# Layer B attention: early staging of the first three head pairs in spent key buffers, direct split of the last two pairs, and a shifted query-projection schedule

A Trainium2 kernel in raw Bass, reviewed for correctness before it was run.

## The reference

~~~python
import math
import jax, jax.numpy as jnp
from jax import lax
import numpy as np
D_MODEL = 1024
BATCH = 1
SEQ = 1024
DEPTH = 2
CHUNK = 64
N_A = DEPTH // 2
N_B = DEPTH - N_A
HEAD_DIM = 64
H_A = D_MODEL // HEAD_DIM
D_ATT = H_A * HEAD_DIM
Q_BLOCK = 128
H_B = D_MODEL // HEAD_DIM
KV_B = 4
GROUP_B = H_B // KV_B
WINDOW = 128
N_WIN_CHUNKS = WINDOW // CHUNK
D_FF = 2816
CONV_W = 3
EPS = 1e-6
NEG = -1e30
kernel_name = "yoco_fox_swa_sink_convffn_adaln"
def _rmsnorm(x, g):
    xf = x.astype(jnp.float32)
    y = xf * lax.rsqrt(jnp.mean(xf * xf, axis=-1, keepdims=True) + EPS)
    return (y * g.astype(jnp.float32)).astype(x.dtype)
def _modulate(x, g, shift, scale):
    return _rmsnorm(x, g) * (1.0 + scale[:, None, :]) + shift[:, None, :]
def _alibi_slopes(n_heads):
    return jnp.exp2(-8.0 * (jnp.arange(n_heads, dtype=jnp.float32) + 1.0) / n_heads)
def _forgetting_attention(h, w_in, b_f, w_o):
    B, S, _ = h.shape
    proj = h @ w_in
    q = proj[..., :D_ATT].reshape(B, S, H_A, HEAD_DIM)
    k = proj[..., D_ATT:2 * D_ATT].reshape(B, S, H_A, HEAD_DIM)
    v = proj[..., 2 * D_ATT:3 * D_ATT].reshape(B, S, H_A, HEAD_DIM)
    logf = jax.nn.log_sigmoid((proj[..., 3 * D_ATT:] + b_f).astype(jnp.float32))
    F = jnp.cumsum(logf, axis=1)
    F_k = F.transpose(0, 2, 1)
    nb = S // Q_BLOCK
    qb = q.reshape(B, nb, Q_BLOCK, H_A, HEAD_DIM).transpose(1, 0, 2, 3, 4)
    Fb = F.reshape(B, nb, Q_BLOCK, H_A).transpose(1, 0, 3, 2)
    kpos = jnp.arange(S)
    scale = 1.0 / math.sqrt(HEAD_DIM)
    def block(args):
        qi, Fi, i = args
        s = jnp.einsum('bqhd,bkhd->bhqk', qi, k).astype(jnp.float32) * scale
        s = s + Fi[..., None] - F_k[:, :, None, :]
        qpos = i * Q_BLOCK + jnp.arange(Q_BLOCK)
        s = jnp.where(kpos[None, :] <= qpos[:, None], s, NEG)
        p = jax.nn.softmax(s, axis=-1).astype(v.dtype)
        return jnp.einsum('bhqk,bkhd->bqhd', p, v)
    o = lax.map(block, (qb, Fb, jnp.arange(nb)))
    o = o.transpose(1, 0, 2, 3, 4).reshape(B, S, D_ATT)
    return o @ w_o
def _band(t):
    B, S, G, Dh = t.shape
    nc = S // CHUNK
    prev = jnp.pad(t[:, :S - CHUNK], ((0, 0), (CHUNK, 0), (0, 0), (0, 0)))
    cur = t.reshape(B, nc, CHUNK, G, Dh)
    prev = prev.reshape(B, nc, CHUNK, G, Dh)
    return jnp.concatenate([prev, cur], axis=2)
def _shared_kv(x, c_act, g, ada_w, ada_b, w_kv):
    B, S, _ = x.shape
    mod = c_act @ ada_w + ada_b
    shift, scale = jnp.split(mod, 2, axis=-1)
    h = _modulate(x, g, shift, scale)
    kv = h @ w_kv
    k = kv[..., :KV_B * HEAD_DIM].reshape(B, S, KV_B, HEAD_DIM)
    v = kv[..., KV_B * HEAD_DIM:].reshape(B, S, KV_B, HEAD_DIM)
    return _band(k), _band(v)
def _swa_sinks(h, w_q, sinks, w_o, k_band, v_band):
    B, S, _ = h.shape
    nc = S // CHUNK
    q = (h @ w_q).reshape(B, nc, CHUNK, KV_B, GROUP_B, HEAD_DIM)
    s = jnp.einsum('bnqgrd,bnkgd->bngrqk', q, k_band).astype(jnp.float32) / math.sqrt(HEAD_DIM)
    qi = jnp.arange(CHUNK)
    kj = jnp.arange(N_WIN_CHUNKS * CHUNK)
    dist = jnp.abs(qi[:, None] + CHUNK - kj[None, :]).astype(jnp.float32)
    slopes = _alibi_slopes(H_B).reshape(KV_B, GROUP_B)
    s = s - slopes[None, None, :, :, None, None] * dist[None, None, None, None]
    valid = (jnp.arange(nc)[:, None] > 0) | (kj[None, :] >= CHUNK)
    s = jnp.where(valid[None, :, None, None, None, :], s, NEG)
    sink = sinks.astype(jnp.float32).reshape(KV_B, GROUP_B)[None, None, :, :, None, None]
    m = jnp.maximum(jnp.max(s, axis=-1, keepdims=True), sink)
    e = jnp.exp(s - m)
    denom = jnp.sum(e, axis=-1, keepdims=True) + jnp.exp(sink - m)
    p = (e / denom).astype(v_band.dtype)
    o = jnp.einsum('bngrqk,bnkgd->bnqgrd', p, v_band).reshape(B, S, H_B * HEAD_DIM)
    return o @ w_o
def _conv_ffn(h, w_up, conv_w, conv_b, w_down):
    S = h.shape[1]
    u = h @ w_up
    up = jnp.pad(u, ((0, 0), (CONV_W - 1, 0), (0, 0)))
    conv = conv_b + sum(conv_w[j] * up[:, j:j + S] for j in range(CONV_W))
    gate, val = jnp.split(conv, 2, axis=-1)
    return (jax.nn.silu(gate) * val) @ w_down
def setup_inputs(seed: int = 0) -> dict:
    key = jax.random.key(seed)
    ks = jax.random.split(key, 24)
    D = D_MODEL
    nrm = jax.random.normal
    f32 = jnp.float32
    return {
        "x": nrm(ks[0], (BATCH, SEQ, D), f32),
        "c": nrm(ks[1], (BATCH, D), f32),
        "ada_w": nrm(ks[2], (DEPTH, D, 6 * D), f32) * (0.5 * D ** -0.5),
        "ada_b": nrm(ks[3], (DEPTH, 6 * D), f32) * 0.02,
        "norm1_g": 1.0 + 0.02 * nrm(ks[4], (DEPTH, D), f32),
        "norm2_g": 1.0 + 0.02 * nrm(ks[5], (DEPTH, D), f32),
        "a_w_in": nrm(ks[6], (N_A, D, 3 * D_ATT + H_A), f32) * D ** -0.5,
        "a_b_f": 2.0 + 0.5 * nrm(ks[7], (N_A, H_A), f32),
        "a_w_o": nrm(ks[8], (N_A, D_ATT, D), f32) * D_ATT ** -0.5,
        "kv_ada_w": nrm(ks[9], (D, 2 * D), f32) * (0.5 * D ** -0.5),
        "kv_ada_b": nrm(ks[10], (2 * D,), f32) * 0.02,
        "kv_norm_g": 1.0 + 0.02 * nrm(ks[11], (D,), f32),
        "kv_w": nrm(ks[12], (D, 2 * KV_B * HEAD_DIM), f32) * D ** -0.5,
        "b_w_q": nrm(ks[13], (N_B, D, H_B * HEAD_DIM), f32) * D ** -0.5,
        "b_sinks": nrm(ks[14], (N_B, H_B), f32),
        "b_w_o": nrm(ks[15], (N_B, H_B * HEAD_DIM, D), f32) * (H_B * HEAD_DIM) ** -0.5,
        "ffn_w_up": nrm(ks[16], (DEPTH, D, 2 * D_FF), f32) * D ** -0.5,
        "ffn_conv_w": nrm(ks[17], (DEPTH, CONV_W, 2 * D_FF), f32) * CONV_W ** -0.5,
        "ffn_conv_b": nrm(ks[18], (DEPTH, 2 * D_FF), f32) * 0.02,
        "ffn_w_down": nrm(ks[19], (DEPTH, D_FF, D), f32) * D_FF ** -0.5,
        "final_g": 1.0 + 0.02 * nrm(ks[20], (D,), f32),
    }
def reference(x, c, ada_w, ada_b, norm1_g, norm2_g, a_w_in, a_b_f, a_w_o,
              kv_ada_w, kv_ada_b, kv_norm_g, kv_w, b_w_q, b_sinks, b_w_o,
              ffn_w_up, ffn_conv_w, ffn_conv_b, ffn_w_down, final_g):
    c_act = jax.nn.silu(c)
    k_band = v_band = None
    for l in range(DEPTH):
        mod = c_act @ ada_w[l] + ada_b[l]
        sh1, sc1, g1, sh2, sc2, g2 = jnp.split(mod, 6, axis=-1)
        if l == N_A:
            k_band, v_band = _shared_kv(x, c_act, kv_norm_g, kv_ada_w, kv_ada_b, kv_w)
        h = _modulate(x, norm1_g[l], sh1, sc1)
        if l < N_A:
            y = _forgetting_attention(h, a_w_in[l], a_b_f[l], a_w_o[l])
        else:
            j = l - N_A
            y = _swa_sinks(h, b_w_q[j], b_sinks[j], b_w_o[j], k_band, v_band)
        x = x + g1[:, None, :] * y
        h = _modulate(x, norm2_g[l], sh2, sc2)
        x = x + g2[:, None, :] * _conv_ffn(h, ffn_w_up[l], ffn_conv_w[l], ffn_conv_b[l], ffn_w_down[l])
    return _rmsnorm(x, final_g)
_drawn_inputs = setup_inputs
def setup_inputs(seed=0):
    import zlib
    import numpy as np
    out = dict(_drawn_inputs(seed))
    spreads = {}
    factors = {'norm1_g': 8.0,
     'norm2_g': 6.618,
     'kv_ada_b': 8.0,
     'kv_norm_g': 8.0,
     'b_sinks': 4.38,
     'ffn_conv_b': 7.198,
     'final_g': 2.937}
    for name, (base, spread) in spreads.items():
        noise = np.random.default_rng([zlib.crc32(name.encode()), seed]).standard_normal(out[name].shape)
        drawn = base * np.exp(spread * noise) if base else spread * noise
        out[name] = __import__('jax').numpy.asarray(drawn.astype(out[name].dtype))
    for name, factor in factors.items():
        out[name] = (out[name] * factor).astype(out[name].dtype)
    return out
~~~

## The kernel before

This version passed the check below.

Parts that the change does not touch are left out, as marked.

~~~python
from contextlib import ExitStack
import numpy as np
import concourse.bass as bass
from concourse import mybir
F32 = mybir.dt.float32
F32R = mybir.dt.float32r
ALU = mybir.AluOpType
ACT = mybir.ActivationFunctionType
P = 128
D = 1024
S = 1024
HALF = 512
KT = D // P
HD = 64
NH = D // HD
KV = 4
CH = 64
FF = 2816
FT = FF // P
NG = 4
EPS = 1e-6
NEG = -1e30
QSCALE = 1.0 / 8.0
W_ATT_A = 0
W_OUT_A = W_ATT_A + 6 * NG
W_FFN = [W_OUT_A + 8, 0]
W_KV = W_FFN[0] + 3 * FT
W_Q_B = W_KV + 4
W_OUT_B = W_Q_B + 8
W_FFN[1] = W_OUT_B + 8
W_TILES = W_FFN[1] + 3 * FT
RAW = 2
SPL = 3
M_SH1, M_SC1, M_G1, M_SH2, M_SC2, M_G2 = (8 * i for i in range(6))
M_L1 = 48
M_KV = 96
G_N1, G_N2, G_KV, G_FIN = 0, 16, 32, 40
TASKS = [(0, kb) for kb in range(4)] + [(1, kb) for kb in range(8)]
NT = len(TASKS)
LAG = 3
NP = 4
MAXIMA = [(i, 0) for i in range(8)] + [(i, 1) for i in range(4, 8)]
NM = len(MAXIMA)
MAX_V = [0, 0, 0, 3, 3, 3, 3, 0]
MAX_K = (1, 4, 7)
MAX_T = [2, 1, 1, 1, 1, 1, 1, 2, 2, 0, 0, 0]
V_EARLY = 3
V_TASK = 4 * NT - V_EARLY
PREFACE = 16
FILL = [2] * 16 + [1] * 24 + [2] * 4
FILL_FIRST = [1] * 40 + [2] * 4
PAIR_LOADS = {27: (0, 1, 2), 28: (3, 4), 30: (5,), 33: (6,)}
PAIR_SPLITS = {28: (0,), 29: (1,), 30: (2,), 31: (3,), 32: (4,), 33: (5,)}
OUT_BESIDE = {30: (0,), 31: (1,), 32: (2,), 33: (3,), 34: (4, 5)}
PAIRS_BEHIND = [6, 7]
OUT_BEHIND = [6]
LOAD_6 = 34
X_EARLY = {28: 0, 30: 1}
ADA_EARLY = 27
CB_EARLY = 34
ROWS_EARLY = (38, 40, 43, 45)
OUT_A_BESIDE = {25: (0,), 28: (1,), 31: (2,), 34: (3,), 37: (4,), 40: (5,), 44: (6,)}
PAIRS = FT
NORMAL = 2
PRODUCTS = [("A11", "B11", 3), ("A12", "B21", 0), ("S1", "T1", 1), ("S2", "T2", 3), ("S4", "B22", 1),
            ("A22", "T4", 2), ("S3", "T3", 3)]
T_AT = {"T1": 0, "T3": 1, "T2": 2, "T4": 3}
BLOCKS = 4 * NORMAL + 9 * (PAIRS - NORMAL) + 4
AHEAD = 2
# ... lines 70 to 94 left out
LAST = 6
# ... lines 96 to 99 left out
SUM_OUT, SUM_DOWN = 3, 2
SUM_NEXT = {1: 3, 2: 4, 3: 3}
# ... lines 102 to 126 left out
def program(nc, x_t, c_row, ada_t, mod_b, gains, w_stream, w_f, b_f, sinks, conv, ident, mask,
            stair, alibi, out_t):
    ctx = ExitStack()
    with ctx:
        base = (nc.sbuf_base + 63) // 64 * 64
        K_ = 1024
        def at(name, shape, dt, kb):
            return nc.alloc_sbuf_tensor_at(name, shape, dt, offset=base + int(kb * K_))
        def sem(name):
            return ctx.enter_context(nc.semaphore(name))
        H = at("H", [P, KT, 2, S], F32R, 0)
# ... lines 138 to 140 left out
        X = at("X", [P, KT, S], F32, 64)
        w_raw = at("w_raw", [P, RAW, 1024], F32, 96)
        w_spl = at("w_spl", [P, SPL, 2, 1024], F32R, 104)
        QS = [at(f"QS{i}", [P, 2, S], F32R, kb) for i, kb in enumerate((64, 80))]
        QM = [at(f"QM{i}", [P, 2, S], F32R, kb) for i, kb in enumerate((72, 88))]
        KS = [at(f"KS{i}", [P, 2, S], F32R, kb) for i, kb in enumerate((128, 144))]
        KL = [at(f"KL{i}", [P, 2, S], F32R, kb) for i, kb in enumerate((136, 152))]
        V = at("V", [P, KT, 2, 6, HD], F32R, 160)
        negF = at("negF", [P, 2, S], F32, 184)
        PH = [at(f"PH{i}", [P, HALF], F32R, 192 + 2 * i) for i in range(NP)]
        PF = [at(f"PF{i}", [P, HALF], F32, 200 + 2 * i) for i in range(NP)]
        PL = [at(f"PL{i}", [P, HALF], F32R, 200 + 2 * i) for i in range(NP)]
# ... lines 153 to 173 left out
        Y = at("Y", [P, KT, S], F32, 0)
# ... lines 175 to 177 left out
        TB = at("TB", [P, 4, 2, 4, HALF], F32R, 128)
# ... lines 179 to 190 left out
        PAD = CH
        KSB = at("KSB", [P, KV, PAD + S], F32R, 128)
        KLB = at("KLB", [P, KV, PAD + S], F32R, 145)
        VB = at("VB", [P, 8, KV, 2, HD], F32R, 162)
        VBs = at("VBs", [P, 8, KV, 2, HD], F32R, 64)
        QB = at("QB", [P, 2, S // CH, 2, CH], F32R, 80)
        PB = [at(f"PB{i}", [P, 4, P], F32, kb) for i, kb in enumerate((178, 180, 196))]
        PTB = [at(f"PTB{i}", [P, 2, 512], F32R, kb) for i, kb in enumerate((182, 200))]
# ... lines 199 to 201 left out
        CB = 215.5
# ... lines 203 to 226 left out
        BK = [ctx.enter_context(nc.psum_tensor(f"bank{i}", [P, 4, HALF], F32)) for i in range(2)]
        def bank(i, lo=0, hi=HALF):
            return BK[i // 4][:, i % 4, lo:hi]
        def pair(i):
            return BK[i // 4][:, i % 4:i % 4 + 2, :].rearrange("p a b -> p (a b)")
        PV_BANK, PJ_BANK = 6, 7
        dO = nc.dram_tensor("scratch_o", [8, P, S], F32).ap()
        dX = nc.dram_tensor("scratch_x", [KT, P, S], F32).ap()
        dF = nc.dram_tensor("scratch_f", [16, S], F32).ap()
        dC = nc.dram_tensor("scratch_c", [1, D], F32).ap()
# ... lines 237 to 284 left out
        p_hi = sem("p_hi")
        p_lo = sem("p_lo")
        pv_ps = sem("pv_ps")
        o_ln = sem("o_ln")
        o_rec = sem("o_rec")
        o_add = sem("o_add")
        o_out = [sem(f"o_out{i}") for i in range(2)]
        o_outB = [[sem(f"o_outB{i}{e}") for e in range(2)] for i in range(2)]
        o_in = [sem(f"o_in{k}") for k in range(KT)]
        o_hi = sem("o_hi")
        o_lo = sem("o_lo")
        wo_ps = sem("wo_ps")
        wo_ev = sem("wo_ev")
        up_ps = sem("up_ps")
        b_hi = sem("b_hi")
        b_ready = sem("b_ready")
        b_used = sem("b_used")
        s_sum = sem("s_sum")
        tt_f = sem("tt_f")
# ... lines 304 to 344 left out
        MODS = [(G_N1, M_SC1, M_SH1), (G_N2, M_SC2, M_SH2), (G_KV, M_KV + 8, M_KV),
                (G_N1 + 8, M_L1 + M_SC1, M_L1 + M_SH1), (G_N2 + 8, M_L1 + M_SC2, M_L1 + M_SH2)]
        def tile_order(pos):
            return pos - 3 * FT * sum(pos >= w0 + 3 * FT for w0 in W_FFN)
        def block_at(layer, b, part, lo=0, hi=HALF):
            u = (W_FFN[layer] + b // 2) % SPL
            return w_spl[:, u, part, b % 2 * HALF + lo:b % 2 * HALF + hi]
# ... lines 352 to 355 left out
        def weight_source(layer, p, name):
# ... lines 357 to 359 left out
            return raw_at(layer, t + (name in ("S1", "A22")), int(name in ("A12", "S4", "A22")))
        def hid_at(it, s, part):
            if it == FT // 2 - 1:
                return TB[:, 2, part, 2 * s:2 * s + 2, :]
            return H[:, 2 * s:2 * s + 2, part, HALF:S]
        def half_of(h):
            return slice(h * HALF, h * HALF + HALF)
        def hf_at(hn, k, h):
# ... lines 368 to 378 left out
        def _(sp):
# ... lines 380 to 393 left out
            def store_x(h):
                for j in range(4):
                    sp.wait_ge(dn_ev, 80 + 8 * h + 2 * j + 2)
                    sp.dma_start(dX.rearrange("k p s -> p k s")[:, 2 * j:2 * j + 2, half_of(h)],
                                 X[:, 2 * j:2 * j + 2, half_of(h)]).then_inc(x_out[h], 16)
            for pos in range(3, W_TILES):
                if pos in (W_KV + 2, W_KV + 3):
# ... lines 401 to 403 left out
                if pos == W_OUT_A + 4:
                    for pr in range(KT - 2):
                        if pr == 0:
                            sp.wait_ge(qk_ps, 8 * NG)
                        for e in range(2):
                            sp.wait_ge(o_out[e], 16 * (pr + 1))
                        sp.dma_start(Hf[:, pr, 1], dO[pr]).then_inc(o_in[pr], 16)
                layer = sum(pos - RAW >= w0 for w0 in W_FFN) - 1
                if layer >= 0 and pos - RAW < W_FFN[layer] + 3 * FT:
# ... lines 413 to 416 left out
            for h in range(2):
                for kt in range(KT):
                    sp.wait_ge(y_done, 8 * h + kt + 1)
                    sp.dma_start(out_t[kt, :, half_of(h)], Y[:, kt, half_of(h)]).then_inc(y_out, 16)
            sp.wait_ge(y_out, 16 * 16)
        @block.gpsimd
        def _(pool):
# ... lines 424 to 476 left out
            def ffn(layer):
# ... lines 478 to 490 left out
                for p in range(NORMAL):
                    halves = [(0, 0), (1, 0), (0, 1), (1, 1)] if p == 0 else [(0, 0), (0, 1), (1, 0), (1, 1)]
                    for i, (gv, half) in enumerate(halves):
# ... lines 494 to 499 left out
                        pool.tensor_scalar(block_at(layer, b, 0), raw_at(layer, t, half), 1.0, 1.0, ALU.mult,
                                           ALU.mult).then_inc(b_hi, 1)
                        low(b, raw_at(layer, t, half))
                for p in range(NORMAL, PAIRS):
# ... lines 504 to 529 left out
            for pr in range(KT - 1):
                pool.wait_ge(o_in[pr], 16)
                for q in range(0, S, 256):
                    last = pool.tensor_scalar(H[:, pr, 0, q:q + 256], Hf[:, pr, 1, q:q + 256], 1.0, 1.0, ALU.mult, ALU.mult)
                last.then_inc(o_hi, 1)
                pool.wait_ge(o_hi, pr + 1)
                for q in range(0, S, 256):
                    last = pool.tensor_tensor(H[:, pr, 1, q:q + 256], Hf[:, pr, 1, q:q + 256],
                                              H[:, pr, 0, q:q + 256].bitcast(F32), ALU.subtract)
                last.then_inc(o_lo, 1)
            for pos in range(W_OUT_A + 3, W_FFN[0]):
                tile(pos)
# ... lines 542 to 552 left out
            ffn(0)
            tile(W_KV)
            for m in range(1, 7):
                add_squares(2, m, 0)
            for m in range(1, 4):
                add_squares(2, m, 1)
            tile(W_KV + 1)
            for m in range(4, 7):
                add_squares(2, m, 1)
            for pos in range(W_KV + 2, W_FFN[1]):
                tile(pos)
            ffn(1)
            for h in range(2):
                for m in range(1, 7 - h):
                    add_squares(4, m, h)
        @block.tensor
        def _(pe):
            def product(dst, stat, mov, ks=range(KT), release=0):
                for k in ks:
                    for a, b in ((0, 0), (0, 1), (1, 0)):
                        last = pe.matmul(dst, stat(k, a), mov(k, b), start=(k == 0 and a + b == 0),
                                         stop=(k == KT - 1 and a == 1))
                        if release:
                            last.then_inc(w_used, release)
                            release = 0
                return last
            def h_cols(lo, n):
                return lambda k, part: H[:, k, part, lo:lo + n]
            def w_tile(u):
# ... lines 582 to 604 left out
            for k in range(KT):
                pe.wait_ge(h_lo, k + 1)
                for tt in range(8):
# ... lines 608 to 612 left out
                    if k == KT - 1:
                        last.then_inc(v_ps, 1)
            def qk_step(n, k, release=0):
                pos, hh = qk_pos(n), qk_part(n)[1]
                if k == 0:
# ... lines 618 to 728 left out
                dst = bank(2 + chunk % 2, lo - c * HALF, HALF)
                e = hl % 2
                high = V[:, kb, hl // 2, e:e + 2, :].rearrange("p a b -> p (a b)")
                low = V[:, kb, hl // 2, 3 + e:5 + e, :].rearrange("p a b -> p (a b)")
                slot = n_task % NP
                pe.matmul(dst, high, PH[slot][:, 0:n], start=(kb == 0), stop=False, skip_group_check=True)
                pe.matmul(dst, low, PH[slot][:, 0:n], start=False, stop=False, skip_group_check=True)
                pe.matmul(dst, high, PL[slot][:, 0:n], start=False, stop=(kb >= 4 * c),
                          skip_group_check=True).then_inc(pv_ps, 1)
            def out_step(layer, m, k, release=0):
                for hh in range(2):
                    last = product(bank(4 + 2 * ((m + 1) % 2) + hh), w_tile([W_OUT_A, W_OUT_B][layer] + m),
                                   h_cols(hh * HALF, HALF), [k], release=release * (hh == 0))
                if k == KT - 1:
                    last.then_inc(wo_ps, 1)
            def out_first(layer, ks):
                for k in ks:
                    if k == 0:
                        pe.wait_ge(w_ready, tile_order([W_OUT_A, W_OUT_B][layer]) + 1)
                        if layer:
                            pe.wait_ge(qB_lo, 16)
                        else:
                            pe.wait_ge(qk_lo, 64)
                    pe.wait_ge(o_lo, 8 * layer + k + 1)
                    out_step(layer, 0, k, int(k == 0) * layer)
            for c in range(NM):
                maximum(0, c)
                if c < 4:
                    qk_step(3, 2 * c, int(c == 0))
                    qk_step(3, 2 * c + 1)
                else:
                    for i in (2 * c - 8, 2 * c - 7):
                        qk_step(4 + i // KT, i % KT, int(i == 0))
# ... lines 762 to 787 left out
            def out_tile(layer, m):
                pe.wait_ge(w_ready, tile_order([W_OUT_A, W_OUT_B][layer] + m) + 1)
                if m >= 2:
                    pe.wait_ge(wo_ev, 10 * layer + m - 1)
                for k in range(KT):
                    out_step(layer, m, k, int(k == 0))
            def out_last(layer):
                for h in range(2):
                    for m in (LAST, LAST + 1):
                        if h == 0:
                            pe.wait_ge(w_ready, tile_order([W_OUT_A, W_OUT_B][layer] + m) + 1)
                            pe.wait_ge(wo_ev, 10 * layer + m - 1)
                        for k in range(KT):
# ... lines 801 to 806 left out
            def out_two(layer, ks):
                out_first(layer, ks)
                pe.wait_ge(w_ready, tile_order([W_OUT_A, W_OUT_B][layer] + 1) + 1)
                if layer:
                    pe.wait_ge(o_addB, 64)
                else:
                    pe.wait_ge(p_exp, NT * NH)
# ... lines 814 to 956 left out
            for k in range(KT):
# ... lines 958 to 968 left out
                last.then_inc(vk_ps, 1)
            def q_quarter(hp, qd):
                if qd == 0:
                    pe.wait_ge(w_ready, tile_order(W_Q_B + hp) + 1)
                if qd % 2 == 0 and 2 * hp + qd // 2 >= 2:
                    pe.wait_ge(qB_lo, 2 * hp + qd // 2 - 1)
                for k in range(4 * (qd % 2), 4 * (qd % 2) + 4):
                    if hp == 0 and qd < 2:
                        pe.wait_ge(h_lo, H_0[3] + k + 1)
                    last = product(bank(q_bank(hp, qd // 2)), w_tile(W_Q_B + hp), h_cols(qd // 2 * HALF, HALF), [k],
                                   release=int(qd == 0 and k == 0))
                if qd % 2:
                    last.then_inc(qB_ps, 1)
            def scores_b(u):
                hp, qd = u // 4, u % 4
                if qd == 0:
                    pe.wait_ge(qB_lo, 2 * hp + 2)
                if u >= 2:
                    pe.wait_ge(sB_read, u - 1)
                for j in range(4):
                    n = 4 * qd + j
                    q = QB[:, hp % 2, n, :, :].rearrange("p e q -> p (e q)")
                    pe.matmul(bank(u % 2, j * P, j * P + P), q, KSB[:, hp // 2, n * CH:n * CH + P],
                              start=True, stop=False)
                    last = pe.matmul(bank(u % 2, j * P, j * P + P), q, KLB[:, hp // 2, n * CH:n * CH + P],
                                     start=False, stop=True)
                last.then_inc(sB_ps, 1)
            def turn_b(u):
                pe.wait_ge(pB, u + 1)
# ... lines 998 to 1002 left out
            def values_b(u):
# ... lines 1004 to 1006 left out
                if u >= 2:
                    pe.wait_ge(o_addB, 2 * (u - 1))
                for j in range(4):
                    n = 4 * qd + j
                    v = (VB if n % 2 else VBs)[:, n // 2, g, :, :].rearrange("p a b -> p (a b)")
                    for part in range(2):
                        last = pe.matmul(bank(4 + u % 2, j * P, j * P + P), v, PTB[u % 2][:, part, j * P:j * P + P],
                                         start=(part == 0), stop=(part == 1))
                last.then_inc(pvB_ps, 1)
            pe.wait_ge(kb_lo, 3)
            for qd in range(4):
                q_quarter(0, qd)
            pe.wait_ge(kb_lo, 8)
            q_quarter(1, 0)
            for u in range(35):
                if u < 32:
                    scores_b(u)
                if u == 3:
                    pe.wait_ge(vs_in, 32)
                if 2 <= u <= 33:
                    turn_b(u - 2)
                if u >= 3:
                    values_b(u - 3)
                if u < 27:
                    q_quarter((u + 1) // 4 + 1, (u + 1) % 4)
                out_first(1, OUT_BESIDE.get(u, ()))
            out_two(1, OUT_BEHIND)
            for m in range(2, LAST):
                out_tile(1, m)
            out_last(1)
            ffn(1)
            square_sum(4, 1)
        @block.scalar
        def _(act):
# ... lines 1041 to 1045 left out
            def vg_high(pos):
                act.wait_ge(raw_in[pos], 16)
                nc.scalar.activation(wvg[:, 4 * pos:4 * pos + 4, 0, 0:256], w_raw[:, pos, :].rearrange("p (k n) -> p k n", n=256),
                                     ACT.Copy).then_inc(w_hi, 1)
            def out_square(layer, m):
                n = 1 + 2 * layer
# ... lines 1052 to 1055 left out
            def late_square(layer, m, h):
                n = 1 + 2 * layer
                act.wait_ge(wo_ev, out_count(layer, m, h))
                act.wait_ge(ss_done, SS_0[n] + m - 2)
                nc.scalar.activation(sq_at(n, m, h), X[:, m, half_of(h)], ACT.Square).then_inc(sq_done, 1)
            def down_square(layer, m, h):
                n = 2 + 2 * layer
# ... lines 1063 to 1067 left out
                elif h:
                    act.wait_ge(ss_done, SS_0[n] + 4 + m)
                nc.scalar.activation(sq_at(n, m, h), X[:, m, half_of(h)], ACT.Square).then_inc(sq_done, 1)
            def logs():
                nc.scalar.preload_act_table_set("natural_log_exp_and_others")
# ... lines 1073 to 1084 left out
            def modulate(hn, used=None):
                sh = MODS[hn][2]
                for k in range(KT):
# ... lines 1088 to 1098 left out
                    if hn == 0 and k == 5:
                        act.wait_ge(raw_in[0], 32)
                        nc.scalar.activation(w_spl[:, 2, 0], w_raw[:, 0], ACT.Copy).then_inc(w_hi, 1)
            def modulated(hn, k, h):
                j, sh = 8 * h + k, MODS[hn][2]
# ... lines 1104 to 1148 left out
            nc.scalar.activation(mask_r[:], mask_f[:], ACT.Copy)
            nc.scalar.activation(wvg[:, :, 0, 256:272], wf_raw[:], ACT.Copy).then_inc(const_r, 1)
            modulate(0)
            def load_negf(h):
# ... lines 1153 to 1161 left out
            def qk_high(n, e):
# ... lines 1163 to 1166 left out
                if is_k:
                    nc.scalar.activation(KS[pp][64:128, e, cols], rows, ACT.Copy)
                    nc.scalar.activation(KS[pp][0:64, e, cols], rows, ACT.Copy).then_inc(qk_hi, 1)
                else:
                    nc.scalar.activation(QM[pp][0:64, e, cols], rows, ACT.Copy, scale=QSCALE)
                    nc.scalar.activation(QS[pp][0:64, e, cols], rows, ACT.Copy, scale=QSCALE).then_inc(qk_hi, 1)
            def v_high(g, j):
                b, tt = (6 + j % 2, j) if g else ((4 + j) % 8, (4 + j) % 8)
# ... lines 1175 to 1296 left out
            def ffn(layer):
# ... lines 1298 to 1341 left out
                def high(it, s):
# ... lines 1343 to 1347 left out
                    nc.scalar.activation(hid_at(it, s, 0), cV[:, s].rearrange("p (a b) -> p a b", a=2),
                                         ACT.Copy).then_inc(hid_hi, 1)
                def load_ada(p, i):
                    done, n, half, _ = ada_steps(p)
# ... lines 1352 to 1467 left out
            for b in range(4):
                nc.scalar.activation(VB[:, 2 * b:2 * b + 2, :, 0, :],
                                     bank(4 + b).rearrange("p (t h d) -> p t h d", t=2, h=4),
                                     ACT.Copy).then_inc(kb_hi, 1)
            act.wait_ge(h_lo, H_0[4])
            act.wait_ge(kb_lo, 8)
            act.dma_start(VBs[64:128].bitcast(F32), VB[0:64].bitcast(F32)).then_inc(vs_in, 16)
            act.dma_start(VBs[0:64, 1:8].bitcast(F32), VB[64:128, 0:7].bitcast(F32)).then_inc(vs_in, 16)
            def q_high(hp, hh):
                act.wait_ge(qB_ps, 2 * hp + hh + 1)
                for e in range(2):
                    rows = bank(q_bank(hp, hh))[64 * e:64 * e + 64].rearrange("p (n q) -> p n q", q=CH)
                    last = nc.scalar.activation(QB[0:64, hp % 2, 8 * hh:8 * hh + 8, e, :], rows, ACT.Copy,
                                                scale=QSCALE)
                last.then_inc(qB_hi, 1)
            q_high(0, 0)
            q_high(0, 1)
            def send_pair(hp):
                act.wait_ge(o_addB, 8 * hp + 8)
                for e in range(2):
                    act.dma_start(dO[hp, 64 * e:64 * e + 64, :], O_stB[hp % 2][64 * e:64 * e + 64]
                                  ).then_inc(o_outB[hp % 2][e], 16)
            def load_pair(k):
                if k == 0:
                    act.wait_ge(qB_ps, 16)
                for e in range(2):
                    act.wait_ge(o_outB[k % 2][e], 16 * (k // 2 + 1))
                act.dma_start(Hf[:, k, 1], dO[k]).then_inc(o_in[k], 16)
            def pair_high(k):
                act.wait_ge(o_in[k], 16 * (2 if k < KT - 1 else 1))
                nc.scalar.activation(H[:, k, 0], Hf[:, k, 1], ACT.Copy).then_inc(o_hi, 1)
            for u in range(35):
                if 2 <= u <= 33:
                    v = u - 2
                    act.wait_ge(tB_ps, v + 1)
                    if v >= 2:
                        act.wait_ge(pvB_ps, v - 1)
                    nc.scalar.activation(PTB[v % 2][:, 0], bank(2 + v % 2), ACT.Copy).then_inc(ptB_hi, 1)
                if u >= 7 and u % 4 == 3:
                    send_pair(u // 4 - 1)
                if u >= 3:
                    v = u - 3
                    act.wait_ge(pvB_ps, v + 1)
                    for e in range(2):
                        if 2 * v + e >= 2:
                            act.wait_ge(o_addB, 2 * v + e - 1)
                        src = bank(4 + v % 2)[64 - 64 * e:128 - 64 * e].rearrange("p (n e q) -> p n e q", e=2, q=CH)
                        nc.scalar.activation(O_tmpB[64 * e:64 * e + 64], src[:, :, e, :], ACT.Copy).then_inc(o_tmpB, 1)
                if u < 32:
                    hp = u // 4
                    act.wait_ge(mB, u + 1)
                    for j in range(4):
                        nc.scalar.activation(PB[u % 3][:, j, :], PB[u % 3][:, j, :], ACT.Exp,
                                             bias=nmB[:, u % 2, j:j + 1], accum_out=dnB[:, u % 2, j:j + 1])
                    nc.scalar.activation(esB[:, u % 2], nmB[:, u % 2], ACT.Exp,
                                         bias=sink_s[:, hp:hp + 1]).then_inc(expB, 1)
                if u < 27 and u % 2 == 0:
                    q_high((u + 1) // 4 + 1, (u + 1) % 4 // 2)
                for k in PAIR_LOADS.get(u, ()):
                    load_pair(k)
                for k in PAIR_SPLITS.get(u, ()):
                    pair_high(k)
            send_pair(7)
            for k in PAIRS_BEHIND[:-1][:2]:
                pair_high(k)
            load_pair(7)
            for k in PAIRS_BEHIND[2:-1]:
                pair_high(k)
            for j in range(4):
                act.dma_start(X[:, 2 * j:2 * j + 2], dX.rearrange("k p s -> p k s")[
                    :, 2 * j:2 * j + 2]).then_inc(x_in[j], 16)
            pair_high(7)
            for m in range(LAST):
                out_square(1, m)
            last_squares(1, 4)
            ffn(1)
            logs()
            for h in range(2):
                for m in range(8):
                    down_square(1, m, h)
                    if h == 1 and m == 3:
# ... lines 1549 to 1551 left out
        def _(dve):
            V_ = nc.vector
# ... lines 1554 to 1571 left out
            def scaled(hn, k):
                if k >= 2:
                    dve.wait_ge(h_hi, H_0[hn] + k - 1)
                V_.tensor_tensor(tn[:, k % 2], X[:, k], rstd[:], ALU.mult).then_inc(t_done, 1)
            def low(hn, k):
                dve.wait_ge(h_hi, H_0[hn] + k + 1)
                V_.tensor_tensor(H[:, k, 1], hf[:, k % 2], H[:, k, 0].bitcast(F32), ALU.subtract).then_inc(h_lo, 1)
            def half_scaled(hn, k, h):
                n, j = {1: 1, 2: 2, 4: 3}[hn], 8 * h + k
# ... lines 1581 to 1586 left out
                V_.tensor_tensor(tn_at(hn, k, h), X[:, k, half_of(h)], (rstdF if hn in (1, 4) else rstd)[:, half_of(h)],
                                 ALU.mult).then_inc(t_done, 1)
            def half_low(hn, k, h):
                dve.wait_ge(h_hi, H_0[hn] + 8 * h + k + 1)
                V_.tensor_tensor(H[:, k, 1, half_of(h)], hf_at(hn, k, h), H[:, k, 0, half_of(h)].bitcast(F32),
                                 ALU.subtract).then_inc(h_lo, 1)
            def second_half(hn):
                for k in range(KT + 1):
# ... lines 1595 to 1598 left out
            def row_dot(raw, cb, begin, col):
                V_.tensor_tensor_reduce(raw, raw, cb, 1.0, begin, ALU.mult, ALU.add, col).then_inc(ada_step, 1)
            def mod_row(raw, cb, b):
                row_dot(raw, cb, modb[:, b:b + 1], mods[:, b:b + 1])
# ... lines 1603 to 1605 left out
            for k in range(1, KT, 2):
                dve.wait_ge(x_in[k // 2], 16)
                if k >= 4:
                    dve.wait_ge(sum_ps, k - 3)
                V_.tensor_tensor(sqD[:, k // 2 % 2], X[:, k], X[:, k], ALU.mult).then_inc(sq_dve, 1)
            dve.wait_ge(cact_done, 1)
            dve.wait_ge(gain_in, 32)
# ... lines 1613 to 1624 left out
            V_.tensor_tensor(wvg[:, :, 1, 256:272], wf_raw[:], wvg[:, :, 0, 256:272].bitcast(F32),
                             ALU.subtract).then_inc(vg_in, 1)
            for k in range(KT):
                if k + 1 < KT:
# ... lines 1629 to 1639 left out
            def v_low(g, j):
                b, tt = (6 + j % 2, j) if g else ((4 + j) % 8, (4 + j) % 8)
                dve.wait_ge(v_hi, 8 * g + j + 1)
                V_.tensor_tensor(V[:, tt, :, 3:6:2, :], bank(b, 0, 256).rearrange("p (a e d) -> p a e d", a=2, e=2),
                                 V[:, tt, :, 0:3:2, :].bitcast(F32), ALU.subtract).then_inc(v_lo, 1)
            dve.wait_ge(v_ps, 8)
            for b in range(2):
                V_.tensor_tensor(zb[:, 4 * b:4 * b + 4, :], BK[b][:, :, 256:272],
                                 bf_s[:, None, :].to_broadcast([P, 4, 16]), ALU.add).then_inc(z_v, 1)
            dve.wait_ge(z_v, 2)
            V_.scalar_tensor_tensor(za[:], zb[:], -1.0, zb[:], ALU.mult, ALU.max).then_inc(z_v, 1)
            v_low(0, 0)
            v_low(0, 1)
# ... lines 1653 to 1655 left out
            dve.wait_ge(z_a, 2)
            V_.tensor_tensor(lf[:], zb[:], zl[:], ALU.subtract).then_inc(z_v, 1)
            for j in range(2, 8):
                v_low(0, j)
            def qk_low(n, e):
# ... lines 1661 to 1664 left out
                if is_k:
                    V_.tensor_tensor(KL[pp][0:64, e, cols], rows, KS[pp][0:64, e, cols].bitcast(F32),
                                     ALU.subtract).then_inc(qk_lo, 1)
                else:
                    V_.scalar_tensor_tensor(QS[pp][64:128, e, cols], rows, QSCALE, QS[pp][0:64, e, cols].bitcast(F32),
                                            ALU.mult, ALU.subtract).then_inc(qk_lo, 1)
            def row_max(h, c):
                i, half = MAXIMA[c]
# ... lines 1673 to 1824 left out
            def ffn(layer):
# ... lines 1826 to 1852 left out
                def low_part(it, s):
                    dve.wait_ge(hid_hi, FT * layer + 2 * it + s + 1)
                    V_.tensor_tensor(hid_at(it, s, 1), cV[:, s].rearrange("p (a b) -> p a b", a=2),
                                     hid_at(it, s, 0).bitcast(F32), ALU.subtract).then_inc(hid_lo, 1)
                def sum_of(p, i, copies, b, op, kept):
                    dve.wait_ge(up_ps, up_count(layer, p, i))
# ... lines 1859 to 1863 left out
                def residual(it, m):
# ... lines 1865 to 1869 left out
                    V_.scalar_tensor_tensor(X[:, m], pair(4 + 2 * (m % 2)), mods[:, gc + m:gc + m + 1], X[:, m],
                                            ALU.mult, ALU.add).then_inc(dn_ev, 1)
                def last_residual(m, h):
                    dve.wait_ge(dn_ps, d0 + 80 + 8 * h + m + 1)
                    if h == 0:
                        dve.wait_ge(dn_ev, d0 + 72 + m + 1)
                    V_.scalar_tensor_tensor(X[:, m, half_of(h)], bank(4 + m % 4), mods[:, gc + m:gc + m + 1],
                                            X[:, m, half_of(h)], ALU.mult, ALU.add).then_inc(dn_ev, 1)
                def half_residual(p, i):
                    residual((p - NORMAL) // 2, 4 * (p % 2) + i)
                def mod_half(p, i):
# ... lines 1881 to 1884 left out
                    if i == 0 and p in (2, 3, 12):
                        dve.wait_ge(cbf_in, 16 * [2, 3, 12].index(p) + 16)
                    part = mods_a[:, b % 64:b % 64 + 1]
                    row_dot(ada_raw_f[:, j % 2], cbF[:], modb[:, b:b + 1] if first else part,
# ... lines 1889 to 1975 left out
            for b in range(4):
                dve.wait_ge(kb_hi, 4 + b + 1)
                V_.tensor_tensor(VB[:, 2 * b:2 * b + 2, :, 1, :],
                                 bank(4 + b).rearrange("p (t h d) -> p t h d", t=2, h=4),
                                 VB[:, 2 * b:2 * b + 2, :, 0, :].bitcast(F32), ALU.subtract).then_inc(kb_lo, 1)
            dve.wait_ge(h_hi, H_0[4])
            V_.memset(VBs[0:64, 0].bitcast(F32), 0.0)
            def q_low(hp, hh):
                dve.wait_ge(qB_hi, 2 * hp + hh + 1)
                ch = slice(8 * hh, 8 * hh + 8)
                for e in range(2):
                    rows = bank(q_bank(hp, hh))[64 * e:64 * e + 64].rearrange("p (n q) -> p n q", q=CH)
                    last = V_.scalar_tensor_tensor(QB[64:128, hp % 2, ch, e, :], rows, QSCALE,
                                                   QB[0:64, hp % 2, ch, e, :].bitcast(F32), ALU.mult, ALU.subtract)
                last.then_inc(qB_lo, 1)
            q_low(0, 0)
            q_low(0, 1)
            dve.wait_ge(bias_in, 16)
            def pair_low(k):
                dve.wait_ge(o_hi, 8 + k + 1)
                V_.tensor_tensor(H[:, k, 1], Hf[:, k, 1], H[:, k, 0].bitcast(F32), ALU.subtract).then_inc(o_lo, 1)
            for u in range(35):
                if u < 32:
                    b, hp = u % 2, u // 4
                    dve.wait_ge(sB_ps, u + 1)
                    if u >= 3:
                        dve.wait_ge(tB_ps, u - 2)
                    for j in range(4):
                        if u % 4 == 0 and j == 0:
                            V_.memset(PB[u % 3][:, 0, 0:CH], NEG)
                            last = V_.tensor_tensor_reduce(PB[u % 3][:, j, CH:P], bank(b, CH, P), bias_s[:, hp, CH:P],
                                                           1.0, NEG, ALU.add, ALU.max, mxB[:, b, j:j + 1])
                        else:
                            last = V_.tensor_tensor_reduce(PB[u % 3][:, j, :], bank(b, j * P, j * P + P), bias_s[:, hp, :],
                                                           1.0, NEG, ALU.add, ALU.max, mxB[:, b, j:j + 1])
                    last.then_inc(sB_read, 1)
                    dve.wait_ge(sB_read, u + 1)
                    V_.tensor_scalar(nmB[:, b], mxB[:, b], sink_s[:, hp:hp + 1], -1.0, ALU.max, ALU.mult).then_inc(mB, 1)
                if u <= 27 and u % 2:
                    q_low(u // 4 + 1, u % 4 // 2)
                if 2 <= u <= 33:
                    v = u - 2
                    dve.wait_ge(ptB_hi, v + 1)
                    V_.tensor_tensor(PTB[v % 2][:, 1], bank(2 + v % 2), PTB[v % 2][:, 0].bitcast(F32),
                                     ALU.subtract).then_inc(ptB_lo, 1)
                if 1 <= u <= 32:
                    v = u - 1
                    b = v % 2
                    dve.wait_ge(expB, v + 1)
# ... lines 2025 to 2028 left out
                    V_.tensor_tensor(PB[v % 3][:], PB[v % 3][:], rdB[:, b, :, None].to_broadcast([P, 4, P]),
                                     ALU.mult).then_inc(pB, 1)
                if u >= 3:
                    v = u - 3
                    if v % 4 == 0 and v >= 8:
                        for e in range(2):
                            dve.wait_ge(o_outB[v // 4 % 2][e], 16 * (v // 8))
                    dve.wait_ge(o_tmpB, 2 * v + 2)
                    for e in range(2):
                        src = bank(4 + v % 2)[64 * e:64 * e + 64].rearrange("p (n e q) -> p n e q", e=2, q=CH)
                        dst = O_stB[v // 4 % 2][64 * e:64 * e + 64, v % 4 * 256:v % 4 * 256 + 256].rearrange(
                            "p (n q) -> p n q", q=CH)
                        V_.tensor_tensor(dst, src[:, :, e, :], O_tmpB[64 * e:64 * e + 64], ALU.add).then_inc(o_addB, 1)
                for k in PAIR_SPLITS.get(u, ()):
                    pair_low(k)
            for k in PAIRS_BEHIND:
                pair_low(k)
            out_proj(1)
            ffn(1)
            for h in range(2):
                dve.wait_ge(rs_done, 1 + 2 * 3 + h + 1)
                for k in range(KT):
                    V_.scalar_tensor_tensor(Y[:, k, half_of(h)], X[:, k, half_of(h)], gain[:, G_FIN + k:G_FIN + k + 1],
                                            rstd[:, half_of(h)], ALU.mult, ALU.mult).then_inc(y_done, 1)
INPUTS = ["x_t", "c_row", "ada_t", "mod_b", "gains", "w_stream", "w_f", "b_f", "sinks", "conv",
          "ident", "mask", "stair", "alibi"]
# ... lines 2055 to 2106 left out
def kernel(**inputs):
# ... lines 2108 to 2112 left out
    for name in INPUTS:
        v = np.ascontiguousarray(laid[name])
        arrays[f"in_{name}"] = v
        args.append(nc.dram_tensor(f"in_{name}", v.shape, mybir.dt.from_np(v.dtype), kind="ExternalInput").ap())
    args.append(nc.dram_tensor("out_0", (KT, P, S), F32, kind="ExternalOutput").ap())
# ... lines 2118 to 2121 left out
~~~

## The change

The change shortens the hand-over from the windowed attention to its output projection. Pairs 0 to 2 are loaded into key slices that the scores no longer need, split there by the Pool engine, used by the first output tile straight away and copied into `H` for the later tiles. Pairs 6 and 7 skip the DRAM round trip and are split half by half out of `O_stB`. The query quarters move one step later, and each score group waits only for the half of `QB` that it reads.

~~~diff
--- before.py
+++ after.py
@@ -48,12 +48,13 @@
 V_TASK = 4 * NT - V_EARLY
 PREFACE = 16
 FILL = [2] * 16 + [1] * 24 + [2] * 4
 FILL_FIRST = [1] * 40 + [2] * 4
-PAIR_LOADS = {27: (0, 1, 2), 28: (3, 4), 30: (5,), 33: (6,)}
-PAIR_SPLITS = {28: (0,), 29: (1,), 30: (2,), 31: (3,), 32: (4,), 33: (5,)}
-OUT_BESIDE = {30: (0,), 31: (1,), 32: (2,), 33: (3,), 34: (4, 5)}
-PAIRS_BEHIND = [6, 7]
+STAGED = 3
+STAGE_LOADS = {10: 0, 18: 1, 25: 2}
+PAIR_LOADS = {27: (3, 4), 29: (5,)}
+PAIR_SPLITS = {29: (3,), 30: (4,), 32: (5,)}
+OUT_BESIDE = {29: (0,), 30: (1,), 31: (2,), 32: (3,), 33: (4,), 34: (5,)}
 OUT_BEHIND = [6]
 LOAD_6 = 34
 X_EARLY = {28: 0, 30: 1}
 ADA_EARLY = 27
@@ -290,8 +291,10 @@
         o_add = sem("o_add")
         o_out = [sem(f"o_out{i}") for i in range(2)]
         o_outB = [[sem(f"o_outB{i}{e}") for e in range(2)] for i in range(2)]
         o_in = [sem(f"o_in{k}") for k in range(KT)]
+        st_hi = sem("st_hi")
+        st_lo = sem("st_lo")
         o_hi = sem("o_hi")
         o_lo = sem("o_lo")
         wo_ps = sem("wo_ps")
         wo_ev = sem("wo_ev")
@@ -558,10 +561,23 @@
                 add_squares(2, m, 1)
             tile(W_KV + 1)
             for m in range(4, 7):
                 add_squares(2, m, 1)
+            def stage(k):
+                pool.wait_ge(o_in[k], 16 * 2)
+                for q in range(0, S, 256):
+                    last = pool.tensor_scalar(KSB[:, k, q:q + 256], KLB[:, k, q:q + 256].bitcast(F32), 1.0, 1.0,
+                                              ALU.mult, ALU.mult)
+                last.then_inc(st_hi, 1)
+                pool.wait_ge(st_hi, k + 1)
+                for q in range(0, S, 256):
+                    last = pool.tensor_tensor(KLB[:, k, q:q + 256], KLB[:, k, q:q + 256].bitcast(F32),
+                                              KSB[:, k, q:q + 256].bitcast(F32), ALU.subtract)
+                last.then_inc(st_lo, 1)
             for pos in range(W_KV + 2, W_FFN[1]):
                 tile(pos)
+                if pos in (W_Q_B + 5, W_Q_B + 7, W_OUT_B + 1):
+                    stage((W_Q_B + 5, W_Q_B + 7, W_OUT_B + 1).index(pos))
             ffn(1)
             for h in range(2):
                 for m in range(1, 7 - h):
                     add_squares(4, m, h)
@@ -734,12 +750,18 @@
                 pe.matmul(dst, high, PH[slot][:, 0:n], start=(kb == 0), stop=False, skip_group_check=True)
                 pe.matmul(dst, low, PH[slot][:, 0:n], start=False, stop=False, skip_group_check=True)
                 pe.matmul(dst, high, PL[slot][:, 0:n], start=False, stop=(kb >= 4 * c),
                           skip_group_check=True).then_inc(pv_ps, 1)
+            def staged_cols(lo):
+                return lambda k, part: (KSB, KLB)[part][:, k, lo:lo + HALF]
             def out_step(layer, m, k, release=0):
+                if layer and m == 1 and k < STAGED:
+                    pe.wait_ge(o_in[k], 16 * 4)
                 for hh in range(2):
+                    early = layer and m == 0 and k < STAGED
                     last = product(bank(4 + 2 * ((m + 1) % 2) + hh), w_tile([W_OUT_A, W_OUT_B][layer] + m),
-                                   h_cols(hh * HALF, HALF), [k], release=release * (hh == 0))
+                                   staged_cols(hh * HALF) if early else h_cols(hh * HALF, HALF), [k],
+                                   release=release * (hh == 0))
                 if k == KT - 1:
                     last.then_inc(wo_ps, 1)
             def out_first(layer, ks):
                 for k in ks:
@@ -748,9 +770,12 @@
                         if layer:
                             pe.wait_ge(qB_lo, 16)
                         else:
                             pe.wait_ge(qk_lo, 64)
-                    pe.wait_ge(o_lo, 8 * layer + k + 1)
+                    if layer and k < STAGED:
+                        pe.wait_ge(st_lo, k + 1)
+                    else:
+                        pe.wait_ge(o_lo, (8 - STAGED) * layer + k + 1)
                     out_step(layer, 0, k, int(k == 0) * layer)
             for c in range(NM):
                 maximum(0, c)
                 if c < 4:
@@ -980,10 +1005,10 @@
                 if qd % 2:
                     last.then_inc(qB_ps, 1)
             def scores_b(u):
                 hp, qd = u // 4, u % 4
-                if qd == 0:
-                    pe.wait_ge(qB_lo, 2 * hp + 2)
+                if qd % 2 == 0:
+                    pe.wait_ge(qB_lo, 2 * hp + qd // 2 + 1)
                 if u >= 2:
                     pe.wait_ge(sB_read, u - 1)
                 for j in range(4):
                     n = 4 * qd + j
@@ -1016,9 +1041,8 @@
             pe.wait_ge(kb_lo, 3)
             for qd in range(4):
                 q_quarter(0, qd)
             pe.wait_ge(kb_lo, 8)
-            q_quarter(1, 0)
             for u in range(35):
                 if u < 32:
                     scores_b(u)
                 if u == 3:
@@ -1026,10 +1050,10 @@
                 if 2 <= u <= 33:
                     turn_b(u - 2)
                 if u >= 3:
                     values_b(u - 3)
-                if u < 27:
-                    q_quarter((u + 1) // 4 + 1, (u + 1) % 4)
+                if u < 28:
+                    q_quarter(u // 4 + 1, u % 4)
                 out_first(1, OUT_BESIDE.get(u, ()))
             out_two(1, OUT_BEHIND)
             for m in range(2, LAST):
                 out_tile(1, m)
@@ -1486,25 +1510,37 @@
                 act.wait_ge(o_addB, 8 * hp + 8)
                 for e in range(2):
                     act.dma_start(dO[hp, 64 * e:64 * e + 64, :], O_stB[hp % 2][64 * e:64 * e + 64]
                                   ).then_inc(o_outB[hp % 2][e], 16)
+            def stage_load(k):
+                act.wait_ge(sB_ps, 8 * k + 8)
+                for e in range(2):
+                    act.wait_ge(o_outB[k % 2][e], 16 * (k // 2 + 1))
+                act.dma_start(KLB[:, k, 0:S].bitcast(F32), dO[k]).then_inc(o_in[k], 16)
+            def staged_copy(k):
+                act.wait_ge(st_lo, k + 1)
+                act.dma_start(H[:, k, 0].bitcast(F32), KSB[:, k, 0:S].bitcast(F32)).then_inc(o_in[k], 16)
+                act.dma_start(H[:, k, 1].bitcast(F32), KLB[:, k, 0:S].bitcast(F32)).then_inc(o_in[k], 16)
             def load_pair(k):
-                if k == 0:
+                if k == STAGED:
                     act.wait_ge(qB_ps, 16)
                 for e in range(2):
                     act.wait_ge(o_outB[k % 2][e], 16 * (k // 2 + 1))
                 act.dma_start(Hf[:, k, 1], dO[k]).then_inc(o_in[k], 16)
             def pair_high(k):
-                act.wait_ge(o_in[k], 16 * (2 if k < KT - 1 else 1))
+                act.wait_ge(o_in[k], 16 * 2)
                 nc.scalar.activation(H[:, k, 0], Hf[:, k, 1], ACT.Copy).then_inc(o_hi, 1)
+            def last_high(k, h):
+                act.wait_ge(o_addB, 8 * k + 4 + 4 * h)
+                nc.scalar.activation(H[:, k, 0, half_of(h)], O_stB[k % 2][:, half_of(h)], ACT.Copy).then_inc(o_hi, 1)
             for u in range(35):
                 if 2 <= u <= 33:
                     v = u - 2
                     act.wait_ge(tB_ps, v + 1)
                     if v >= 2:
                         act.wait_ge(pvB_ps, v - 1)
                     nc.scalar.activation(PTB[v % 2][:, 0], bank(2 + v % 2), ACT.Copy).then_inc(ptB_hi, 1)
-                if u >= 7 and u % 4 == 3:
+                if u >= 7 and u % 4 == 3 and u < 31:
                     send_pair(u // 4 - 1)
                 if u >= 3:
                     v = u - 3
                     act.wait_ge(pvB_ps, v + 1)
@@ -1520,24 +1556,28 @@
                         nc.scalar.activation(PB[u % 3][:, j, :], PB[u % 3][:, j, :], ACT.Exp,
                                              bias=nmB[:, u % 2, j:j + 1], accum_out=dnB[:, u % 2, j:j + 1])
                     nc.scalar.activation(esB[:, u % 2], nmB[:, u % 2], ACT.Exp,
                                          bias=sink_s[:, hp:hp + 1]).then_inc(expB, 1)
-                if u < 27 and u % 2 == 0:
-                    q_high((u + 1) // 4 + 1, (u + 1) % 4 // 2)
+                if u < 28 and u % 2:
+                    q_high(u // 4 + 1, u % 4 // 2)
+                if u in STAGE_LOADS:
+                    stage_load(STAGE_LOADS[u])
+                if u == 28:
+                    for k in range(STAGED):
+                        staged_copy(k)
                 for k in PAIR_LOADS.get(u, ()):
                     load_pair(k)
                 for k in PAIR_SPLITS.get(u, ()):
                     pair_high(k)
-            send_pair(7)
-            for k in PAIRS_BEHIND[:-1][:2]:
-                pair_high(k)
-            load_pair(7)
-            for k in PAIRS_BEHIND[2:-1]:
-                pair_high(k)
+                if u == 33:
+                    last_high(6, 0)
+                    last_high(6, 1)
+                if u == 34:
+                    last_high(7, 0)
+            last_high(7, 1)
             for j in range(4):
                 act.dma_start(X[:, 2 * j:2 * j + 2], dX.rearrange("k p s -> p k s")[
                     :, 2 * j:2 * j + 2]).then_inc(x_in[j], 16)
-            pair_high(7)
             for m in range(LAST):
                 out_square(1, m)
             last_squares(1, 4)
             ffn(1)
@@ -1990,10 +2030,16 @@
                 last.then_inc(qB_lo, 1)
             q_low(0, 0)
             q_low(0, 1)
             dve.wait_ge(bias_in, 16)
+            def last_low(k, h):
+                dve.wait_ge(o_hi, 8 + (6 - STAGED) + 2 * (k - 6) + h + 1)
+                last = V_.tensor_tensor(H[:, k, 1, half_of(h)], O_stB[k % 2][:, half_of(h)],
+                                        H[:, k, 0, half_of(h)].bitcast(F32), ALU.subtract)
+                if h:
+                    last.then_inc(o_lo, 1)
             def pair_low(k):
-                dve.wait_ge(o_hi, 8 + k + 1)
+                dve.wait_ge(o_hi, 8 + k - STAGED + 1)
                 V_.tensor_tensor(H[:, k, 1], Hf[:, k, 1], H[:, k, 0].bitcast(F32), ALU.subtract).then_inc(o_lo, 1)
             for u in range(35):
                 if u < 32:
                     b, hp = u % 2, u // 4
@@ -2010,10 +2056,10 @@
                                                            1.0, NEG, ALU.add, ALU.max, mxB[:, b, j:j + 1])
                     last.then_inc(sB_read, 1)
                     dve.wait_ge(sB_read, u + 1)
                     V_.tensor_scalar(nmB[:, b], mxB[:, b], sink_s[:, hp:hp + 1], -1.0, ALU.max, ALU.mult).then_inc(mB, 1)
-                if u <= 27 and u % 2:
-                    q_low(u // 4 + 1, u % 4 // 2)
+                if 2 <= u <= 28 and u % 2 == 0:
+                    q_low((u - 2) // 4 + 1, (u - 2) % 4 // 2)
                 if 2 <= u <= 33:
                     v = u - 2
                     dve.wait_ge(ptB_hi, v + 1)
                     V_.tensor_tensor(PTB[v % 2][:, 1], bank(2 + v % 2), PTB[v % 2][:, 0].bitcast(F32),
@@ -2040,10 +2086,13 @@
                             "p (n q) -> p n q", q=CH)
                         V_.tensor_tensor(dst, src[:, :, e, :], O_tmpB[64 * e:64 * e + 64], ALU.add).then_inc(o_addB, 1)
                 for k in PAIR_SPLITS.get(u, ()):
                     pair_low(k)
-            for k in PAIRS_BEHIND:
-                pair_low(k)
+                if u == 34:
+                    last_low(6, 0)
+                    last_low(6, 1)
+                    last_low(7, 0)
+            last_low(7, 1)
             out_proj(1)
             ffn(1)
             for h in range(2):
                 dve.wait_ge(rs_done, 1 + 2 * 3 + h + 1)
~~~

## The check

The check is the build for the chip, then a run in the instruction-level simulator with its race detector on. The run must end, and the outputs must be finite and agree with the reference within bounds. The ways it can end:

A. it passes
B. a data race: two accesses to the same memory (SBUF, PSUM or DRAM) that nothing orders, a PSUM bank conflict among them
C. a semaphore race: a wait that different increments can meet, or an increment or clear that is not ordered with a wait and can change what the wait sees
D. deadlock or hang: instructions wait on each other for ever, whether the build finds the cycle, the simulator stops, or the run times out
E. NaN or inf turns up in an output or on the way
F. wrong values: finite, but they differ from the reference by more than the check allows
G. a read of memory that was never written or still holds another tile's data, or an access out of bounds
H. the build refuses the kernel: no space, an operand or instruction that the hardware rules do not allow, or a check of the builder such as low-precision accumulation
I. the chip stops the program with an error

## The review, before the run

**Reuse of KSB and KLB (largest risk).** Scores of `hp` read slice `hp // 2`, so slice k is last read at u = 8k+7. `stage_load` waits `sB_ps, 8 * k + 8`, which is 8, 16 and 24. Pool writes only after `o_in[k]` reaches 32, so it inherits that order. Slices are 1088 columns and the staging touches 0:1024 of its own slice, so later scores are undisturbed. The in-place low part is fenced by `st_hi, k + 1`, the same form as the layer A split of `H`.

**o_in counts.** For k < 3, layer A gives 16, `stage_load` makes 32, and the two copies make 64. The copies are issued only after `st_lo`, hence after Pool's wait for 32. PE's `16 * 4` is the full sum, so no partial completions can meet it. Pairs 3 to 5 reach 32 as `pair_high` expects.

**H overwritten.** ACT meets `qB_ps` 16 at u=27, in `q_high(7, 1)` and in `load_pair(3)`. The copies at u=28 and every `last_high` come later in its program. PE reads the copied slices first at m=1, behind the `o_in` wait; m=0 uses `staged_cols`.

**o_hi and o_lo.** From a base of 8, `o_hi` goes 9, 10, 11 for pairs 3 to 5, then 12 to 15 for the four halves. `pair_low` waits 9 to 11 and `last_low` waits 12 to 15. `o_lo` reaches 9, 10, 11, 12, 13, and `out_first` waits 5+k+1, which is 9 to 13.

**O_stB.** Two increments per v give 52, 56, 60 and 64 for the halves of pairs 6 and 7, matching `8 * k + 4 + 4 * h`. DVE reading back its own sums is covered because `o_hi` follows ACT's `o_addB` wait. The removed sends leave 48 on each `o_outB`, the most that any visible wait needs (v=24, v=28, loads 4 and 5). Earlier waits cannot mix increments: DVE waits for pair k-2's store before refilling the buffer.

**Query schedule.** `q_quarter` covers u=0..27, `q_high` odd u=1..27, and `q_low` even u=2..28: 28, 14 and 14 calls. Scores at even u need `qB_lo` u/2+1, which DVE supplies at u-2. Score groups 0,1 read chunks 0 to 7 and groups 2,3 read 8 to 15, so the half waits are right. `QB` of `hp-2` is finished before `hp` is written. Banks 6 and 7 are free at u=29 because `out_first` waits `qB_lo` 16, reached at DVE u=28.

**Deadlock.** Pool blocks in `stage` after tiles Q+5, Q+7 and OUT+1. With three slots those tiles need query tiles 3, 5 and 7 started, at u=8, 16 and 24, and the loads follow at 10, 18 and 25. ACT's wait for `st_lo` 3 at u=28 depends only on its own u=25 load and that tile. At the tail, DVE adds v=31 before any `last_low`, and ACT needs only those adds.

**X reload.** `last_high(7, 1)` waits `o_addB` 64, so `VBs` and `QB` are spent before X lands on them.

**Numerics and dtypes.** High and low parts are written as F32R by Pool, ACT or DVE. Copying rounded data by DMA through `bitcast(F32)` already happens for `VBs`. All staged columns are written before they are read.

**Least trust.** The rest of `out_two` and the overlays near `O_stB` are not shown. A hidden wait for the old totals (`o_lo` 16, `o_hi` 16, `o_outB` 64) would hang. A scratch buffer over 128–162 KB written before the copies finish would race. If m=1 steps 0 to 6 run before pair 7's m=0 step, as `OUT_BEHIND = [6]` suggests, PE's wait for 64 precedes `wo_ps` and closes the second case.

Chances: A 82%, B 7%, C 2%, D 4%, E 0.5%, F 2%, G 1%, H 1%, I 0.5%.

Forecast: A

## The result

The version failed with a data race.

~~~text
PsumBankConflict: PSUM bank conflict (core 0): PE WRITE(bank0) and the earlier Activation READ(bank0) both use PSUM bank 1, partitions 0-31, and nothing orders them: the earlier instruction is Activation instruction #1335 and engine PE is only synchronized with Activation instructions through #1334. Two engines may not access one 2048-byte PSUM bank within the same 32-partition quadrant at the same time, reads included and whether or not their bytes overlap (here partitions 0-63 on Activation and 0-127 on PE): the bank is one single-ported RAM per partition and the hardware does not arbitrate. On trn2 the NEFF runs to completion and NRT reports TRAINIUM_NC_ERROR_TYPE_PSUM_COLLISION (NRT_EXEC_COMPLETED_WITH_ERR, code 1004), a colliding read can return corrupted data and a colliding Activation or DVE write is mostly dropped; measured for every pairing of a PE write, an Activation read or write and a DVE read or write in one block, clean across quadrants and across banks. Order the two with a semaphore wait, or put them on different banks. (neuron-cc's scheduler fences such pairs, in a pass concourse does not run; Tile serializes the accesses to each PSUM bank.)
Prior Instruction I-19151 : ACT Activation wait:S[qB_ps]>=2 out=[dt.float32r@QB_121_set+1024:[[4096, 64], [128, 8], [1, 64]]] in=[dt.float32@bank0_set+512:[[2048, 64], [1, 512]], 0, 0.125, 0] func=ActivationFunctionType.Copy 
Current Instruction I-11128 :  PE Matmult out=[dt.float32@bank0_set+512:[[2048, 128], [1, 128]]] in=[dt.float32r@KSB_117_set+256:[[4352, 128], [1, 128]], dt.float32r@QB_121_set+512:[[4096, 128], [1, 128]]] start_tensor_calc=True stop_tensor_calc=False tile_size=(128, 128) tile_position=(0, 0) 
~~~

## The repair

A later version passed the same check. Against the failing version:

~~~diff
--- before.py
+++ after.py
@@ -1001,19 +1001,19 @@
                     if hp == 0 and qd < 2:
                         pe.wait_ge(h_lo, H_0[3] + k + 1)
                     last = product(bank(q_bank(hp, qd // 2)), w_tile(W_Q_B + hp), h_cols(qd // 2 * HALF, HALF), [k],
                                    release=int(qd == 0 and k == 0))
                 if qd % 2:
                     last.then_inc(qB_ps, 1)
             def scores_b(u):
                 hp, qd = u // 4, u % 4
                 if qd % 2 == 0:
-                    pe.wait_ge(qB_lo, 2 * hp + qd // 2 + 1)
+                    pe.wait_ge(qB_lo, 2 * hp + qd // 2 + 1 if hp else 2)
                 if u >= 2:
                     pe.wait_ge(sB_read, u - 1)
                 for j in range(4):
                     n = 4 * qd + j
                     q = QB[:, hp % 2, n, :, :].rearrange("p e q -> p (e q)")
                     pe.matmul(bank(u % 2, j * P, j * P + P), q, KSB[:, hp // 2, n * CH:n * CH + P],
                               start=True, stop=False)
                     last = pe.matmul(bank(u % 2, j * P, j * P + P), q, KLB[:, hp // 2, n * CH:n * CH + P],
                                      start=False, stop=True)
~~~

## Why

**Which instructions.** The tool's `bank0` is the tensor `BK[0]`, which holds banks 0 to 3. Its element 512 is the start of bank 1.

The earlier instruction waits for `qB_ps` >= 2, reads partitions 0 to 63 and writes `QB` at element 1024. In `q_high`, `QB` element 1024 is chunk 8, `e` = 0, of pair 0. It is therefore the first activation of `q_high(0, 1)`, which reads the second half of pair 0's query projection out of bank 1.

The current instruction reads `QB` at 512 and `KSB` at 256. That is n = 4, so it is the first matmul of `scores_b(1)`, which writes `bank(u % 2, j * P, j * P + P)` with u = 1.

So pair 0's second half is projected into the same bank that the second score group writes.

**What lost the order.** Before the change, `scores_b(0)` executed `pe.wait_ge(qB_lo, 2 * hp + 2)`, a wait for 2. `qB_lo` reaches 2 only when `q_low(0, 1)` is done, and that function first waits `dve.wait_ge(qB_hi, 2 * hp + hh + 1)`, which is 2. The one wait covered both the `QB` data and every read of bank 1.

After the change the line is `pe.wait_ge(qB_lo, 2 * hp + qd // 2 + 1)` under `if qd % 2 == 0:`. The PE's order is then:

- `scores_b(0)` waits for `qB_lo` 1. This implies `qB_hi` 1, the last activation of `q_high(0, 0)`, which fits the tool's #1334.
- `q_quarter(1, 0)` waits for `2 * hp + qd // 2 - 1`, again 1.
- `scores_b(1)` has qd = 1 and u < 2, so it has no wait at all. It writes bank 1.
- `scores_b(2)` would wait for 2, one group too late.

Activation #1335, the next one after #1334, is therefore unordered with the write. The matmuls in between give time but no order. By the code, the vector engine's reads of the same bank in `q_low(0, 1)` are equally unordered; the message printed names only the scalar engine's read.

The new wait is right for the data. Score groups 0 and 1 read only chunks 0 to 7 of `QB`. It is wrong for the PSUM bank that the old wait also protected.

**The repair.** The single changed line is `pe.wait_ge(qB_lo, 2 * hp + qd // 2 + 1 if hp else 2)`. For pair 0 it waits for 2 before the first score group, as the passing version did. Both the scalar and the vector reads of bank 1 are then complete before `scores_b(1)`. This is a real cure: it restores a dependency. It cannot block for ever, because `q_low(0, 1)` stands before the vector engine's loop, `q_high(0, 1)` before the scalar engine's and `q_quarter(0, 3)` before the tensor engine's.

Later pairs keep the half wait and the repaired version passed, so their projection does not share banks 0 and 1 with the scores in a way that the detector objects to.

The staging, the direct split of pairs 6 and 7, and the shifted `q_quarter`, `q_high` and `q_low` schedule stand unchanged in the version that passed. Removing the early `q_quarter(1, 0)` did not remove the order either, since its own wait was only for 1.

**Not settled.** The body of `q_bank` is not printed. The message fixes only bank 1 for pair 0's second half. How often the two accesses would meet in time is not shown.

## On a chip

Harm is possible on a chip whenever the score matmul reaches bank 1 before the projection has been read out. The PSUM page of the Trainium skill says that two engines in one bank and quadrant at the same time raise `PSUM_COLLISION` (status 1004) and that colliding reads return wrong data. By the code, a score written before a later read would also replace queries of pair 0's second half. Whether the timing brings the two together was not run; `scores_b(0)` and `q_quarter(1, 0)` lie between and make it a matter of timing.

## The review in hindsight

The step that went wrong is "Score groups 0,1 read chunks 0 to 7 and groups 2,3 read 8 to 15, so the half waits are right." It checked only the data in `QB` and not what else the old wait for 2 held back. The later sentence on "Banks 6 and 7" concerns u=29; no sentence asks which banks pair 0 is projected into.

The body of `q_bank` is left out, but the printed lines narrow it for pair 0. The value splits read `bank(4 + b)` for b = 0 to 3, and, from their `kb_hi` waits of 5 to 8 and the wait for `kb_lo` 8 before `VB` is copied, their `kb_lo` counts are 5 to 8. The PE runs all of `q_quarter(0, qd)` after `pe.wait_ge(kb_lo, 3)` and waits for 8 only afterwards. In a version that passed, by the waits that are printed, pair 0 therefore could not have been using banks 4 to 7, so its banks lie among 0 to 3. `scores_b` writes banks 0 and 1, and with u = 1 it meets no wait. That was enough to raise the question of a conflict; that the bank is 1 is known from the message.

The review gave B 7% and tied the least trust to hidden totals and scratch buffers, away from this place. Its counts for `o_in`, `o_hi`, `o_lo` and the stage waits fit the repaired run, which keeps those lines.

## What to carry to other kernels

When a wait is weakened or split, list everything that the old value ordered, including the release of the PSUM banks that the producer was reading, and not only the operand that the consumer loads. Check the first trips separately: waits such as `if u >= 2` are absent there, and a prologue may use banks that the steady loop assigns to something else. Where a bank map is hidden, use the surrounding waits to work out which banks it can name.
